# Scratch storage and ordering of the ScalarE squares for the token-major RMS norms in a two-layer DiT block

A Trainium2 kernel in raw Bass, reviewed for correctness before it was run.

## The reference

~~~python
import jax, jax.numpy as jnp
from jax import lax
import numpy as np
D_MODEL = 2048
BATCH = 1
SEQ = 256
DEPTH = 2
GRID_W = 64
CTX_LEN = 256
N_MIXERS = 2
N_HEADS = 16
N_KV_HEADS = 4
HEAD_DIM = D_MODEL // N_HEADS
KV_GROUP = N_HEADS // N_KV_HEADS
KV_DIM = N_KV_HEADS * HEAD_DIM
QKV_DIM = D_MODEL + 2 * KV_DIM
ROPE_THETA = 10000.0
Q_BLOCK = 128
N_FOURIER_GROUPS = 8
FOURIER_GROUP_DIM = D_MODEL // N_FOURIER_GROUPS
D_FF = 4 * D_MODEL
N_MOD = 6
EPS = 1e-6
N_ATTN_LAYERS = (DEPTH + N_MIXERS - 1) // N_MIXERS
N_FOURIER_LAYERS = DEPTH // N_MIXERS
kernel_name = "hybrid_gqa_fourier_dit_block"
def rms_norm(x, g):
    xf = x.astype(jnp.float32)
    y = xf * lax.rsqrt(jnp.mean(xf * xf, axis=-1, keepdims=True) + EPS)
    return (y * g.astype(jnp.float32)).astype(x.dtype)
def modulate(h, shift, scale):
    return h * (1 + scale) + shift
def axial_rope_angles(n_tokens):
    rows = n_tokens // GRID_W
    row = jnp.broadcast_to(jnp.arange(rows)[:, None], (rows, GRID_W)).reshape(-1)
    col = jnp.broadcast_to(jnp.arange(GRID_W)[None, :], (rows, GRID_W)).reshape(-1)
    n_freq = HEAD_DIM // 4
    inv_freq = ROPE_THETA ** (-jnp.arange(n_freq, dtype=jnp.float32) / n_freq)
    ang = jnp.concatenate([row.astype(jnp.float32)[:, None] * inv_freq,
                           col.astype(jnp.float32)[:, None] * inv_freq], axis=-1)
    return jnp.cos(ang), jnp.sin(ang)
def apply_rope(x, cos, sin):
    xp = x.astype(jnp.float32).reshape(x.shape[:-1] + (HEAD_DIM // 2, 2))
    x0, x1 = xp[..., 0], xp[..., 1]
    c = cos[None, :, None, :]
    s = sin[None, :, None, :]
    out = jnp.stack([x0 * c - x1 * s, x0 * s + x1 * c], axis=-1)
    return out.reshape(x.shape).astype(x.dtype)
def project_kv(h, w_kv, k_gain):
    b, n, _ = h.shape
    kv = h @ w_kv
    k, v = jnp.split(kv, 2, axis=-1)
    k = rms_norm(k.reshape(b, n, N_KV_HEADS, HEAD_DIM), k_gain)
    v = v.reshape(b, n, N_KV_HEADS, HEAD_DIM)
    return k, v
def project_qkv(h, w_qkv, q_gain, k_gain):
    b, n, _ = h.shape
    q = rms_norm((h @ w_qkv[:, :D_MODEL]).reshape(b, n, N_HEADS, HEAD_DIM), q_gain)
    k, v = project_kv(h, w_qkv[:, D_MODEL:], k_gain)
    return q, k, v
def latent_attention(q_lat, k_lat, v_lat, k_ctx, v_ctx):
    b, s = q_lat.shape[:2]
    n_blocks = s // Q_BLOCK
    qb = jnp.moveaxis(q_lat.reshape(b, n_blocks, Q_BLOCK, N_KV_HEADS, KV_GROUP, HEAD_DIM), 1, 0)
    scale = HEAD_DIM ** -0.5
    def one_block(q):
        logits = jnp.concatenate([
            jnp.einsum('bqkgd,bskd->bkgqs', q, k_lat),
            jnp.einsum('bqkgd,bskd->bkgqs', q, k_ctx)], axis=-1).astype(jnp.float32) * scale
        p = jax.nn.softmax(logits, axis=-1).astype(v_lat.dtype)
        return (jnp.einsum('bkgqs,bskd->bqkgd', p[..., :s], v_lat)
                + jnp.einsum('bkgqs,bskd->bqkgd', p[..., s:], v_ctx))
    o = lax.map(one_block, qb)
    return jnp.moveaxis(o, 0, 1).reshape(b, s, D_MODEL)
def context_attention(q_ctx, k_ctx, v_ctx):
    b, l = q_ctx.shape[:2]
    q = q_ctx.reshape(b, l, N_KV_HEADS, KV_GROUP, HEAD_DIM)
    logits = jnp.einsum('bqkgd,bskd->bkgqs', q, k_ctx).astype(jnp.float32) * (HEAD_DIM ** -0.5)
    p = jax.nn.softmax(logits, axis=-1).astype(v_ctx.dtype)
    return jnp.einsum('bkgqs,bskd->bqkgd', p, v_ctx).reshape(b, l, D_MODEL)
def fourier_mix(h, w_o):
    b, n, _ = h.shape
    hg = h.astype(jnp.float32).reshape(b, n, N_FOURIER_GROUPS, FOURIER_GROUP_DIM)
    y = jnp.fft.fftn(hg, axes=(1, 3), norm="ortho").real
    return y.reshape(b, n, D_MODEL).astype(h.dtype) @ w_o
def sq_relu_mlp(h, w1, w2):
    return jnp.square(jax.nn.relu(h @ w1)) @ w2
def setup_inputs(seed: int = 0) -> dict:
    key = jax.random.key(seed)
    ks = jax.random.split(key, 16)
    f32 = jnp.float32
    def normal(k, shape, std):
        return jax.random.normal(k, shape, f32) * std
    return {
        "x": normal(ks[0], (BATCH, SEQ, D_MODEL), 1.0),
        "c": normal(ks[1], (BATCH, D_MODEL), 1.0),
        "ctx": normal(ks[2], (BATCH, CTX_LEN, D_MODEL), 1.0),
        "c_ctx": normal(ks[3], (D_MODEL,), 1.0),
        "ada_w": normal(ks[4], (DEPTH, D_MODEL, N_MOD * D_MODEL), 0.02),
        "ada_b": normal(ks[5], (DEPTH, N_MOD * D_MODEL), 0.05),
        "norm_mix_g": 1.0 + normal(ks[6], (DEPTH, D_MODEL), 0.02),
        "norm_mlp_g": 1.0 + normal(ks[7], (DEPTH, D_MODEL), 0.02),
        "attn_w_qkv": normal(ks[8], (N_ATTN_LAYERS, D_MODEL, QKV_DIM), D_MODEL ** -0.5),
        "attn_q_norm_g": 1.0 + normal(ks[9], (N_ATTN_LAYERS, HEAD_DIM), 0.02),
        "attn_k_norm_g": 1.0 + normal(ks[10], (N_ATTN_LAYERS, HEAD_DIM), 0.02),
        "attn_w_o": normal(ks[11], (N_ATTN_LAYERS, D_MODEL, D_MODEL), D_MODEL ** -0.5),
        "fourier_w_o": normal(ks[12], (N_FOURIER_LAYERS, D_MODEL, D_MODEL), D_MODEL ** -0.5),
        "mlp_w1": normal(ks[13], (DEPTH, D_MODEL, D_FF), D_MODEL ** -0.5),
        "mlp_w2": normal(ks[14], (DEPTH, D_FF, D_MODEL), D_FF ** -0.5),
        "final_norm_g": 1.0 + normal(ks[15], (D_MODEL,), 0.02),
    }
def reference(x, c, ctx, c_ctx, ada_w, ada_b, norm_mix_g, norm_mlp_g, attn_w_qkv, attn_q_norm_g,
              attn_k_norm_g, attn_w_o, fourier_w_o, mlp_w1, mlp_w2, final_norm_g):
    cos, sin = axial_rope_angles(x.shape[1])
    silu_c = jax.nn.silu(c)
    silu_cc = jax.nn.silu(c_ctx)
    for i in range(DEPTH):
        mixer = i % N_MIXERS
        j = i // N_MIXERS
        ctx_read_later = any(l % N_MIXERS == 0 for l in range(i + 1, DEPTH))
        mod_lat = (silu_c @ ada_w[i] + ada_b[i])[:, None, :]
        sh1, sc1, g1, sh2, sc2, g2 = jnp.split(mod_lat, N_MOD, axis=-1)
        mod_ctx = silu_cc @ ada_w[i] + ada_b[i]
        csh1, csc1, cg1, csh2, csc2, cg2 = jnp.split(mod_ctx, N_MOD, axis=-1)
        h_lat = modulate(rms_norm(x, norm_mix_g[i]), sh1, sc1)
        if mixer == 0 or ctx_read_later:
            h_ctx = modulate(rms_norm(ctx, norm_mix_g[i]), csh1, csc1)
        if mixer == 0:
            q_l, k_l, v_l = project_qkv(h_lat, attn_w_qkv[j], attn_q_norm_g[j], attn_k_norm_g[j])
            q_l = apply_rope(q_l, cos, sin)
            k_l = apply_rope(k_l, cos, sin)
            if ctx_read_later:
                q_c, k_c, v_c = project_qkv(h_ctx, attn_w_qkv[j], attn_q_norm_g[j], attn_k_norm_g[j])
                o_ctx = context_attention(q_c, k_c, v_c) @ attn_w_o[j]
            else:
                k_c, v_c = project_kv(h_ctx, attn_w_qkv[j][:, D_MODEL:], attn_k_norm_g[j])
            o_lat = latent_attention(q_l, k_l, v_l, k_c, v_c) @ attn_w_o[j]
        else:
            o_lat = fourier_mix(h_lat, fourier_w_o[j])
            if ctx_read_later:
                o_ctx = fourier_mix(h_ctx, fourier_w_o[j])
        x = x + g1 * o_lat
        x = x + g2 * sq_relu_mlp(modulate(rms_norm(x, norm_mlp_g[i]), sh2, sc2), mlp_w1[i], mlp_w2[i])
        if ctx_read_later:
            ctx = ctx + cg1 * o_ctx
            ctx = ctx + cg2 * sq_relu_mlp(modulate(rms_norm(ctx, norm_mlp_g[i]), csh2, csc2),
                                          mlp_w1[i], mlp_w2[i])
    return rms_norm(x, final_norm_g)
_drawn_inputs = setup_inputs
def setup_inputs(seed=0):
    import zlib
    import numpy as np
    out = dict(_drawn_inputs(seed))
    spreads = {}
    factors = {'norm_mix_g': 8.0,
     'norm_mlp_g': 2.786,
     'attn_q_norm_g': 8.0,
     'attn_k_norm_g': 8.0,
     'final_norm_g': 2.774}
    for name, (base, spread) in spreads.items():
        noise = np.random.default_rng([zlib.crc32(name.encode()), seed]).standard_normal(out[name].shape)
        drawn = base * np.exp(spread * noise) if base else spread * noise
        out[name] = __import__('jax').numpy.asarray(drawn.astype(out[name].dtype))
    for name, factor in factors.items():
        out[name] = (out[name] * factor).astype(out[name].dtype)
    return out
~~~

## The kernel before

This version failed with a data race:

~~~text
RaceCondition: Single-core race (core 0)
WRITE(junk_100) without proper synchronization with prior op WRITE(junk_100) which is Activation instruction #350, but this WRITE is only synchronized with Activation instructions through #349.
Prior Instruction I-1998 : ACT Activation wait:S[x_blk]>=1 out=[dt.float32@junk_100_set:[[512, 128], [1, 512]], dt.float32@ss_67_set:[[8, 128], [1, 1]]] in=[dt.float32@x_tm_49_set:[[4096, 128], [1, 512]], 0, 1, 0] func=ActivationFunctionType.Square  update:S[sq_done]++1
Current Instruction I-2000 : ACT Activation wait:S[x_blk]>=2 out=[dt.float32@junk_100_set:[[512, 128], [1, 512]], dt.float32@ss_67_set+1:[[8, 128], [1, 1]]] in=[dt.float32@x_tm_49_set+512:[[4096, 128], [1, 512]], 0, 1, 0] func=ActivationFunctionType.Square  update:S[sq_done]++1
~~~

Parts that the change does not touch are left out, as marked.

~~~python
from contextlib import ExitStack
import numpy as np
import concourse.bass as bass
from concourse import mybir
F32 = mybir.dt.float32
F32R = mybir.dt.float32r
ALU = mybir.AluOpType
ACT = mybir.ActivationFunctionType
AX_X = mybir.AxisListType.X
P = 128
D = 2048
KT = D // P
T = 256
HEADS, KV_HEADS, HD = 16, 4, 128
D_FF = 8192
FT = D_FF // P
GRID_W = 64
EPS = 1e-6
ROOT_D = float(D) ** 0.5
ROOT_HD = float(HD) ** 0.5
SCALE = float(HD) ** -0.5
NC = 1024
RAW = 3
SPLIT = 4
LOOKAHEAD = 4
START = 2 * KT
P_KV = START
P_Q = P_KV + 8
P_WO = (P_Q + 16, P_Q + 160)
P_UP = (P_WO[0] + 16, P_WO[1] + 16)
P_DOWN = (P_UP[0] + 64, P_UP[1] + 64)
N_PIECES = P_DOWN[1] + 64
LAST_SLICE = 2 * N_PIECES
SUMS = [(0, 2), (0, 3), (0, 4), (1, 0), (1, 1), (0, 5), (1, 3), (1, 2), (1, 4), (1, 5)]
ROWS = {0: 0, 5: 1, 7: 2, 9: 3}
COLS = {1: 0, 2: 1, 3: 2, 4: 3, 6: 4, 8: 5}
UP_STEPS = {0: (4, 5, 6), 1: (9,)}
def step_slices(l):
    if l == 0:
        return {44 * j + (12 * t) // 5: (v, t) for j, v in enumerate(UP_STEPS[0]) for t in range(KT)}
    return {6 * t: (9, t) for t in range(KT)}
def turns(l):
    return {42: 4, 82: 5, 122: 6} if l == 0 else {106: 9}
V_C, V_CC, V_MIX, V_MLP, V_FIN, V_QG, V_KG = 0, 16, 32, 64, 96, 112, 113
N_MISC = 114
def layer_block(nc, x, c, ctx_in, c_ctx, ada_w, ada_b, norm_mix_g, norm_mlp_g, w_qkv, q_g, k_g, w_o,
                fourier_w, w1, w2, final_g, ident_in, swap_in, rope_in, dft_in, out):
    stack = ExitStack()
    base = [(nc.sbuf_base + 31) // 32 * 32]
    def place(name, shape, dt, at):
        return nc.alloc_sbuf_tensor_at(name, shape, dt, offset=at)
    def sb(name, shape, dt=F32):
        at = base[0]
        base[0] += (int(np.prod(shape[1:])) * 4 + 31) // 32 * 32
        return place(name, shape, dt, at)
    x_tm = sb("x_tm", [P, 2, D])
    hh_at = base[0]
    hh = sb("hh", [P, KT, 2, T], F32R)
    xT = place("xT", [P, KT, 2, T], F32, hh_at)[:, :, 1, :]
    h_hi, h_lo = hh[:, :, 0, :], hh[:, :, 1, :]
    shared = base[0]
    base[0] += 65536
    raw = sb("raw", [P, RAW, 2, NC])
    w_hi = sb("w_hi", [P, SPLIT, NC], F32R)
    w_lo = sb("w_lo", [P, SPLIT, NC], F32R)
    ada_raw = sb("ada_raw", [P, 2, D])
    base_ada_sum = base[0]
    ada_sum = sb("ada_sum", [P, D])
    g_row = sb("g_row", [P, D])
    ident = sb("ident", [P, P])
    ones = sb("ones", [P, P])
    swap = sb("swap", [P, P])
    bias_col = sb("bias_col", [P, 192])
    mod_col = sb("mod_col", [P, 192])
    misc = sb("misc", [P, N_MISC])
    silu = sb("silu", [P, KT, 2])
    sig = sb("sig", [P, 32])
    start_sum = sb("start_sum", [P, 2 * KT, 2])
    ss = sb("ss", [P, 8])
    rstd = sb("rstd", [P, 2, 2])
    tick = sb("tick", [P, 4])
    modc_col = sb("modc_col", [P, 32])
    a_col = sb("a_col", [P, 6, KT])
    rms = sb("rms", [P, 2, T])
    eps_col = sb("eps_col", [P, 3])
    assert base[0] <= nc.sbuf_usable_end, base[0]
    c_rows = place("c_rows", [P, 2, D], F32, shared + 16384)
    ctxT = place("ctxT", [P, KT, T], F32, shared + 32768)
    vec_rows = place("vec_rows", [P, 3, P], F32, shared + 59392)
    start_rows = place("start_rows", [4, 2 * D], F32, shared)
    silu4 = place("silu4", [P, KT, P], F32R, base_ada_sum)
    sq = place("sq", [P, 2, 2, T], F32, shared + 49152)
    tn = place("tn", [P, 2, 2, T], F32, shared + 53248)
    hc_hi = place("hc_hi", [P, KT, T], F32R, shared)
    hc_lo = place("hc_lo", [P, KT, T], F32R, shared + 16384)
    qT = place("qT", [P, HEADS, T], F32, shared)
    prob = place("prob", [P, 3, 2 * T], F32, shared + 16384)
    probT = place("probT", [P, 2, 4, T], F32, shared + 22528)
    kT = place("kT", [P, KV_HEADS, 2 * T], F32, shared + 32768)
    vS = place("vS", [P, 4, KV_HEADS * HD], F32, shared + 40960)
    hsq = place("hsq", [P, 2, 2 * T], F32, shared + 49152)
    hrms = place("hrms", [P, 2 * T], F32, shared + 53248)
    hrot = place("hrot", [P, 2 * T], F32, shared + 55296)
    rope = place("rope", [P, 2, T], F32, shared + 57344)
    nmax = place("nmax", [P, 32, 4], F32, shared + 60928)
    u = place("u", [P, FT, T], F32, shared)
    z_hi = place("z_hi", [P, 2, 2, 2 * T], F32R, shared)
    z_lo = place("z_lo", [P, 2, 2, 2 * T], F32R, shared + 8192)
    dft = place("dft", [P, 2, 3 * T], F32, shared + 16384)
    dft_hi = place("dft_hi", [P, 2, 3 * T], F32R, shared + 22528)
    dft_lo = place("dft_lo", [P, 2, 3 * T], F32R, shared + 28672)
    gated = place("gated", [P, 2, 512], F32, shared)
    junk = place("junk", [P, 512], F32, shared + 4096)
    late_row = place("late_row", [P, D], F32, shared + 8192)
    y_rows = place("y_rows", [P, 2, D], F32, shared + 16384)
    hT = place("hT", [P, 4, 2, T], F32, shared + 36864)
    xn = place("xn", [P, 2, D], F32, shared + 49152)
    ps = stack.enter_context(nc.psum_tensor("ps", [P, 8, 512], F32))
    def sem(name):
        return stack.enter_context(nc.semaphore(name))
    raw_in = [sem(f"raw_in{i}") for i in range(RAW)]
    ada_in = [sem(f"ada_in{i}") for i in range(2)]
    small_in = sem("small_in")
    x_in = sem("x_in")
    ctx_rows_in = sem("ctx_rows_in")
    dft_in_sem = sem("dft_in_sem")
    ones_set = sem("ones_set")
    silu4_zero = sem("silu4_zero")
    silu4_ready = sem("silu4_ready")
    start_out = sem("start_out")
    start_T = sem("start_T")
    col_T = sem("col_T")
    row_T = sem("row_T")
    row_ready = sem("row_ready")
    bias_in = sem("bias_in")
    biased = sem("biased")
    hi_ready = sem("hi_ready")
    lo_ready = sem("lo_ready")
    slice_done = sem("slice_done")
    ada_used = sem("ada_used")
    mod_ready = sem("mod_ready")
    vec_T = sem("vec_T")
    vec_ready = sem("vec_ready")
    sig_ready = sem("sig_ready")
    silu_ready = sem("silu_ready")
    start_mods = sem("start_mods")
    a_ready = sem("a_ready")
    rows_T = sem("rows_T")
    rows_out = sem("rows_out")
    sq_ready = sem("sq_ready")
    sq_used = sem("sq_used")
    rms_ready = sem("rms_ready")
    eps_set = sem("eps_set")
    hrms_ready = sem("hrms_ready")
    t_ready = sem("t_ready")
    mod_done = sem("mod_done")
    hhi_ready = sem("hhi_ready")
    h_ready = sem("h_ready")
    k_out = sem("k_out")
    v_out = sem("v_out")
    q_out = sem("q_out")
    hsq_ready = sem("hsq_ready")
    hss_ready = sem("hss_ready")
    dve_step = sem("dve_step")
    hnorm_ready = sem("hnorm_ready")
    hswap_ready = sem("hswap_ready")
    head_ready = sem("head_ready")
    score_ready = sem("score_ready")
    max_ready = sem("max_ready")
    exp_ready = sem("exp_ready")
    prob_ready = sem("prob_ready")
    probT_ready = sem("probT_ready")
    probT_out = sem("probT_out")
    pv_ready = sem("pv_ready")
    o_hi_ready = sem("o_hi_ready")
    o_ready = sem("o_ready")
    bank_full = sem("bank_full")
    gated_ready = sem("gated_ready")
    x_blk = sem("x_blk")
    sq_done = sem("sq_done")
    ss_ready = sem("ss_ready")
    root_ready = sem("root_ready")
    xn_ready = sem("xn_ready")
    xT_ready = sem("xT_ready")
    hT_ready = sem("hT_ready")
    h16_ready = sem("h16_ready")
    hl_ready = sem("hl_ready")
    b_out = sem("b_out")
    ab_ready = sem("ab_ready")
    relu_ready = sem("relu_ready")
    u_ready = sem("u_ready")
    ticked = sem("ticked")
    uhi_ready = sem("uhi_ready")
    ulo_ready = sem("ulo_ready")
    fin_in = sem("fin_in")
    dft_hi_ready = sem("dft_hi_ready")
    dft_ready = sem("dft_ready")
    z_mm = sem("z_mm")
    zhi_ready = sem("zhi_ready")
    z_ready = sem("z_ready")
    y_mm = sem("y_mm")
    yhi_ready = sem("yhi_ready")
    y_ready = sem("y_ready")
    fin_out = sem("fin_out")
    out_done = sem("out_done")
    wqkv_v = w_qkv[0].rearrange("(q k p) n -> q p k n", p=P, k=2)
    wo_v = (w_o[0].rearrange("(k p) (h n) -> k p h n", p=P, h=2), fourier_w[0].rearrange("(k p) (h n) -> k p h n", p=P, h=2))
    w1_v = [w1[l].rearrange("(q k p) (b n) -> b q p k n", p=P, k=4, n=512) for l in range(2)]
    w2_v = [w2[l].rearrange("(k p) (h n) -> k p h n", p=P, h=2) for l in range(2)]
    ada_v = [ada_w[l].rearrange("(t p) (m n) -> m t p n", p=P, n=D) for l in range(2)]
    block = stack.enter_context(nc.Block())
    @block.sync
    def _(sp):
        def load_piece(piece, src):
            if piece >= RAW:
                sp.wait_ge(lo_ready, 2 * (piece - RAW) + 2)
            sp.dma_start(raw[:, piece % RAW, :, :], src).then_inc(raw_in[piece % RAW], 16)
        for n in range(START):
            load_piece(n, ada_v[0][n // KT, n % KT].rearrange("p (k n) -> p k n", k=2))
        for q in range(8):
            load_piece(P_KV + q, wqkv_v[q, :, :, D:D + NC])
        for b in range(2):
            for q in range(8):
                load_piece(P_Q + 8 * b + q, wqkv_v[q, :, :, b * NC:(b + 1) * NC])
        for l in range(2):
            for k in range(KT):
                load_piece(P_WO[l] + k, wo_v[l][k])
            for b in range(16):
                for q in range(4):
                    sp_dst = raw[:, (P_UP[l] + 4 * b + q) % RAW, :, :].rearrange("p h (k n) -> p (h k) n", k=2)
                    sp.wait_ge(lo_ready, 2 * (P_UP[l] + 4 * b + q - RAW) + 2)
                    sp.dma_start(sp_dst, w1_v[l][b, q]).then_inc(raw_in[(P_UP[l] + 4 * b + q) % RAW], 16)
            for k in range(FT):
                load_piece(P_DOWN[l] + k, w2_v[l][k])
        sp.wait_ge(out_done, 16 * 8)
    @block.gpsimd
    def _(pool):
        def load_ada(n, src):
            if n >= 2:
                pool.wait_ge(ada_used, n - 1)
            pool.dma_start(ada_raw[:, n % 2, :], src).then_inc(ada_in[n % 2], 16)
        nc.gpsimd.memset(tick[:, 0:2], 0.0).then_inc(ticked, 1)
        for i, (lay, m) in enumerate(SUMS):
            for t in range(KT):
                load_ada(16 * i + t, ada_v[lay][m, t])
    @block.scalar
    def _(act):
        def split_hi(s):
            piece = s // 2
            act.wait_ge(raw_in[piece % RAW], 16 * (piece // RAW + 1))
            if s >= SPLIT:
                act.wait_ge(slice_done, s - SPLIT + 1)
            act.activation(w_hi[:, s % SPLIT, :], raw[:, piece % RAW, s % 2, :], ACT.Copy).then_inc(hi_ready, 1)
        def split_block(first, hook=None, pieces=8):
            for p in range(pieces):
                if hook:
                    hook(p)
                for s in (first + 2 * p + LOOKAHEAD, first + 2 * p + 1 + LOOKAHEAD):
                    split_hi(s)
        def square_pair(n, i, src):
            if 8 * n + i >= 2:
                act.wait_ge(sq_used, 8 * n + i - 1)
            act.activation(sq[:, i % 2], src[:, 2 * i:2 * i + 2, :], ACT.Square).then_inc(sq_ready, 1)
        def root(n, bank, slot):
            act.wait_ge(sq_used, 8 * n + 8)
            act.activation(rms[:, slot, :], ps[:, bank, 0:T], ACT.Sqrt, bias=eps_col[:, 0:1]).then_inc(rms_ready, 1)
        act.dma_start(vec_rows[0:96, 0, :], ada_b[0].rearrange("(t p) -> t p", p=P)).then_inc(small_in, 16)
        act.dma_start(vec_rows[0:96, 1, :], ada_b[1].rearrange("(t p) -> t p", p=P)).then_inc(small_in, 16)
        for r, n, v in ((V_C, 16, c[0]), (V_CC, 16, c_ctx), (V_FIN, 16, final_g), (V_QG, 1, q_g[0]), (V_KG, 1, k_g[0])):
            act.dma_start(vec_rows[r:r + n, 2, :], v.rearrange("(t p) -> t p", p=P)).then_inc(small_in, 16)
        act.dma_start(vec_rows[V_MIX:V_MIX + 32, 2, :], norm_mix_g.rearrange("l (t p) -> (l t) p", p=P)).then_inc(small_in, 16)
        act.dma_start(vec_rows[V_MLP:V_MLP + 32, 2, :], norm_mlp_g.rearrange("l (t p) -> (l t) p", p=P)).then_inc(small_in, 16)
        act.dma_start(ident[:, :], ident_in).then_inc(small_in, 16)
        act.dma_start(swap[:, :], swap_in).then_inc(small_in, 16)
        act.dma_start(g_row[0:1, :], ada_b[0:1, 2 * D:3 * D]).then_inc(bias_in, 16)
        act.dma_start(rope[:, :, :], rope_in.rearrange("a p t -> p a t")).then_inc(small_in, 16)
        act.dma_start(x_tm[:, :, :], x[0].rearrange("(a p) d -> p a d", p=P)).then_inc(x_in, 16)
        act.dma_start(c_rows[:, :, :], ctx_in[0].rearrange("(a p) d -> p a d", p=P)).then_inc(ctx_rows_in, 16)
        act.wait_ge(vec_ready, 3)
        act.activation(sig[:, :], misc[:, 0:32], ACT.Sigmoid).then_inc(sig_ready, 1)
        act.wait_ge(eps_set, 3)
        act.wait_ge(silu_ready, 1)
        act.wait_ge(silu4_zero, 1)
        act.activation(silu4[:, :, 0:4:2], silu[:, :, :], ACT.Copy).then_inc(silu4_ready, 1)
        def start_rows_out(m):
            act.wait_ge(slice_done, 32 * (m + 1))
            act.activation(start_rows[:, m * D:(m + 1) * D], ps[0:4, 4:8, :].rearrange("p b n -> p (b n)"),
                           ACT.Copy).then_inc(start_out, 1)
        def start_hook(n):
            if n == 16:
                act.wait_ge(rows_T, 16)
                start_rows_out(0)
            if n >= 16:
                st = (n - 16) // 8
                if n % 8 == 0:
                    act.wait_ge(rows_out, 8 * st + 8)
                square_pair(st, n % 8, (xT, ctxT)[st])
        for s in range(LOOKAHEAD):
            split_hi(s)
        split_block(0, start_hook, pieces=START)
        start_rows_out(1)
        root(0, 2, 0)
        root(1, 3, 1)
        def both(i):
            for n, dst, shift in ((0, h_hi, mod_col), (1, hc_hi, modc_col)):
                c0 = 2 * i + n
                act.wait_ge(t_ready, c0 + 1)
                for k in range(2):
                    kt = 2 * i + k
                    act.activation(tn[:, n, k], tn[:, n, k], ACT.Identity, bias=shift[:, kt:kt + 1],
                                   scale=a_col[:, n, kt:kt + 1]).then_inc(mod_done, 1)
                act.wait_ge(mod_done, 2 * (c0 + 1))
                act.activation(dst[:, 2 * i:2 * i + 2, :], tn[:, n], ACT.Copy).then_inc(hhi_ready, 1)
        act.wait_ge(a_ready, 2)
        both(0)
        split_block(2 * P_KV, lambda p: both(p + 1) if p < 7 else None)
        act.wait_ge(slice_done, 2 * P_Q)
        for g in range(KV_HEADS):
            act.activation(kT[:, g, :], ps[:, g, :], ACT.Copy).then_inc(k_out, 1)
        def row_out(i, blocks, bank0):
            for b in blocks:
                act.wait_ge(row_T, 4 * ROWS[i] + b + 1)
                act.activation(g_row[:, 512 * b:512 * (b + 1)], ps[:, bank0 + b, :], ACT.Copy).then_inc(row_ready, 1)
        row_out(0, range(4), 4)
        def head_src(r):
            return kT[:, r, :] if r < 4 else qT[:, 2 * (r - 4):2 * (r - 4) + 2, :].rearrange("p a t -> p (a t)")
        def head_square(r):
            if r < 4:
                act.wait_ge(k_out, 4)
            else:
                act.wait_ge(q_out, 4 if r < 8 else 8)
            if r >= 2:
                act.wait_ge(hss_ready, r - 1)
            act.activation(hsq[:, r % 2, :], head_src(r), ACT.Square).then_inc(hsq_ready, 1)
        def head_root(r, bank):
            act.wait_ge(hss_ready, r + 1)
            if r:
                act.wait_ge(hnorm_ready, r)
            act.activation(hrms[:, :], ps[:, bank, :], ACT.Sqrt, bias=eps_col[:, 1:2]).then_inc(hrms_ready, 1)
        def head_hook(r0, bank):
            return lambda p: head_square(r0 + p // 2) if p % 2 == 0 else head_root(r0 + p // 2, bank)
        split_block(2 * P_Q, head_hook(0, 5))
        for b in range(2):
            act.wait_ge(slice_done, 2 * P_Q + 16 * (b + 1))
            for i in range(4):
                act.activation(qT[:, 8 * b + 2 * i:8 * b + 2 * i + 2, :].rearrange("p a t -> p (a t)"),
                               ps[:, 4 * b + i, :], ACT.Copy).then_inc(q_out, 1)
            if b == 0:
                split_block(2 * P_Q + 16, head_hook(4, 1))
        for n in range(37):
            if n < 32:
                act.wait_ge(max_ready, n + 1)
                if n >= 3:
                    act.wait_ge(probT_ready, n - 2)
                act.activation(prob[:, n % 3, :], ps[:, n % 3, :], ACT.Exp, bias=nmax[:, n, 1:2], scale=SCALE,
                               accum_out=nmax[:, n, 2:3]).then_inc(exp_ready, 1)
            if n % 3 == 1 and n <= 10:
                head_square(8 + n // 3)
            if n % 3 == 2 and n <= 11:
                head_root(8 + n // 3, 7)
            m = n - 2
            if 0 <= m < 32:
                h, qt = m // 2, m % 2
                act.wait_ge(probT_ready, m + 1)
                if h >= 2:
                    act.wait_ge(pv_ready, h - 1)
                act.activation(probT[:, h % 2, :, qt * P:(qt + 1) * P],
                               ps[:, 3 + m % 2, :].rearrange("p (s q) -> p s q", s=4), ACT.Copy).then_inc(probT_out, 1)
            if n >= 5 and n % 2 == 1:
                h = (n - 5) // 2
                act.wait_ge(pv_ready, h + 1)
                act.activation(h_hi[:, h, :], ps[:, 5 + h % 2, 0:T], ACT.Copy).then_inc(o_hi_ready, 1)
        def square_bank(q, j):
            act.wait_ge(x_blk, 8 * q + j + 1)
            act.activation(junk[:, :], x_tm[:, j // 4, 512 * (j % 4):512 * (j % 4 + 1)], ACT.Square,
                           accum_out=ss[:, j:j + 1]).then_inc(sq_done, 1)
        def root_of(q, tt):
            act.wait_ge(ss_ready, 2 * q + tt + 1)
            act.activation(rstd[:, tt, 1:2], rstd[:, tt, 0:1], ACT.Sqrt, bias=eps_col[:, 2:3],
                           scale=1.0 / D).then_inc(root_ready, 1)
        def modulate(q, i, bank, shift, gained):
            act.wait_ge(xT_ready, 8 * q + i + 1)
            if i == 0:
                act.wait_ge(a_ready, gained)
            if 8 * q + i >= 4:
                act.wait_ge(hl_ready, 8 * q + i - 3)
            for k in range(2):
                kt = 2 * i + k
                act.activation(hT[:, i % 4, k, :], ps[:, bank, k * T:(k + 1) * T], ACT.Identity, bias=shift[:, kt:kt + 1],
                               scale=a_col[:, q + 2, kt:kt + 1]).then_inc(hT_ready, 1)
        def stage_end(q, next_first):
            for j in range(4):
                square_bank(q, j)
            root_of(q, 0)
            square_bank(q, 4)
            square_bank(q, 5)
            if next_first:
                split_hi(next_first)
            square_bank(q, 6)
            square_bank(q, 7)
            root_of(q, 1)
        for l in range(2):
            if l == 1:
                act.wait_ge(ulo_ready, 32)
                act.dma_start(dft[:, :, :], dft_in.rearrange("(k p) n -> p k n", p=P)).then_inc(dft_in_sem, 16)
                split_hi(2 * P_WO[1] + 1)
                act.wait_ge(dft_in_sem, 16)
                act.activation(dft_hi[:, :, :], dft[:, :, :], ACT.Copy).then_inc(dft_hi_ready, 1)
                shift = mod_col[:, 96:112]
                for i in range(2):
                    modulate(1, i, 6 + i % 2, shift, 4)
                for g in range(9):
                    if g < 8:
                        for nt in range(2):
                            act.wait_ge(z_mm, 2 * g + nt + 1)
                            if g >= 2:
                                act.wait_ge(y_mm, g - 1)
                            act.activation(z_hi[:, g % 2, nt, :], ps[:, 2 * (g % 2) + nt, :], ACT.Copy).then_inc(zhi_ready, 1)
                    if g + 2 < 8:
                        modulate(1, g + 2, 6 + g % 2, shift, 4)
                    if g == 0:
                        row_out(7, range(2), 4)
                    if g >= 1:
                        act.wait_ge(y_mm, g)
                        act.activation(h_hi[:, 2 * g - 2:2 * g, :], ps[:, 4 + (g - 1) % 2, :].rearrange("p (a t) -> p a t", a=2),
                                       ACT.Copy, scale=1.0 / T).then_inc(yhi_ready, 1)
                row_out(7, range(2, 4), 4)
                split_hi(2 * P_WO[1] + 2)
                split_hi(2 * P_WO[1] + 3)
            first = 2 * P_WO[l]
            for s in range(28):
                split_hi(first + s + LOOKAHEAD)
            q = 2 * l
            stage_end(q, 2 * P_UP[l])
            first = 2 * P_UP[l]
            shift = mod_col[:, 96 * l + 48:96 * l + 64]
            split_hi(first + 1)
            modulate(q, 0, 4, shift, 3 + 2 * l)
            split_hi(first + 2)
            modulate(q, 1, 5, shift, 3 + 2 * l)
            split_hi(first + 3)
            modulate(q, 2, 6, shift, 3 + 2 * l)
            def b_half(blk):
                bank0 = 4 * (blk % 2)
                rows = u[:, 4 * blk:4 * blk + 4, :]
                act.wait_ge(slice_done, 2 * P_UP[l] + 8 * (blk + 1))
                act.activation(rows, ps[:, bank0:bank0 + 4, T:2 * T], ACT.Copy).then_inc(b_out, 1)
            def relu_square(blk):
                rows = u[:, 4 * blk:4 * blk + 4, :]
                act.wait_ge(ab_ready, 16 * l + blk + 1)
                act.activation(rows, rows, ACT.Relu).then_inc(relu_ready, 1)
                act.wait_ge(relu_ready, 16 * l + blk + 1)
                act.activation(rows, rows, ACT.Square).then_inc(u_ready, 1)
            for s in range(128):
                blk, p = s // 8, s % 8
                if blk == 0 and p < 5:
                    modulate(q, p + 3, 4 + (p + 3) % 4, shift, 3 + 2 * l)
                if blk and p == 0:
                    b_half(blk - 1)
                if s < 124:
                    split_hi(first + s + LOOKAHEAD)
                if blk and p == 1:
                    relu_square(blk - 1)
                if l == 0 and s == 46:
                    act.dma_start(g_row[0:1, :], ada_b[0:1, 5 * D:6 * D]).then_inc(bias_in, 16)
                if l == 1 and s == 8:
                    act.dma_start(g_row[0:1, :], ada_b[1:2, 5 * D:6 * D]).then_inc(bias_in, 16)
                if s in turns(l) and turns(l)[s] in ROWS:
                    row_out(turns(l)[s], range(4), 4 * ((blk + 1) % 2))
            first = 2 * P_DOWN[l]
            def u_hi(i):
                if i < 8:
                    act.wait_ge(slice_done, first - 8 + i + 1)
                else:
                    act.wait_ge(slice_done, first + 4 * (i - 8) + 4)
                slot = 2 * (i % 8)
                act.activation(h_hi[:, slot:slot + 2, :], u[:, 2 * i:2 * i + 2, :], ACT.Copy).then_inc(uhi_ready, 1)
            act.wait_ge(u_ready, 16 * l + 15)
            for i in range(3):
                u_hi(i)
            split_hi(first)
            split_hi(first + 1)
            b_half(15)
            split_hi(first + 2)
            relu_square(15)
            split_hi(first + 3)
            for s in range(124):
                if s % 4 == 0 and s // 4 + 3 < 32:
                    if s // 4 + 3 == 30:
                        act.wait_ge(u_ready, 16 * l + 16)
                    u_hi(s // 4 + 3)
                split_hi(first + s + LOOKAHEAD)
                if l == 0 and s == 80:
                    act.wait_ge(ulo_ready, 8)
                    act.dma_start(late_row[0:1, :], ada_b[1:2, 2 * D:3 * D]).then_inc(bias_in, 16)
                if l == 1 and s == 80:
                    act.wait_ge(ulo_ready, 32 + 8)
                    act.dma_start(late_row[:, :], final_g.partition_broadcast(P)).then_inc(fin_in, 16)
            stage_end(2 * l + 1, 2 * P_WO[1] if l == 0 else None)
        for tt in range(2):
            for b in range(4):
                act.wait_ge(fin_out, 4 * tt + b + 1)
                act.dma_start(out[0, tt * P:(tt + 1) * P, 512 * b:512 * (b + 1)],
                              y_rows[:, tt, 512 * b:512 * (b + 1)]).then_inc(out_done, 16)
    @block.vector
    def _(dve):
        def split_lo(s):
            dve.wait_ge(hi_ready, s + 1)
            nc.vector.tensor_tensor(w_lo[:, s % SPLIT, :], raw[:, s // 2 % RAW, s % 2, :],
                                    w_hi[:, s % SPLIT, :].bitcast(F32), ALU.subtract).then_inc(lo_ready, 1)
        def ada_step(v, t):
            n = KT * v + t
            dve.wait_ge(ada_in[n % 2], 16 * (n // 2 + 1))
            if t == 0 and v - 1 in ROWS:
                dve.wait_ge(row_T, 4 * ROWS[v - 1] + 4)
            if n > 0:
                dve.wait_ge(ada_used, n)
            col = silu[:, t, 0:1]
            if t == 0:
                ins = nc.vector.tensor_scalar(ada_sum[:, :], ada_raw[:, n % 2, :], col, None, ALU.mult)
            else:
                ins = nc.vector.scalar_tensor_tensor(ada_sum[:, :], ada_raw[:, n % 2, :], col, ada_sum[:, :],
                                                     ALU.mult, ALU.add)
            ins.then_inc(ada_used, 1)
        def add_bias(v, row):
            dve.wait_ge(ada_used, KT * v + KT)
            dve.wait_ge(bias_in, 16 * (ROWS[v] + 1))
            nc.vector.tensor_tensor(ada_sum[0:1, :], ada_sum[0:1, :], row[0:1, :], ALU.add).then_inc(biased, 1)
        def take_col(v, bank):
            lay, m = SUMS[v]
            col = 96 * lay + 16 * m
            dve.wait_ge(col_T, COLS[v] + 1)
            nc.vector.tensor_tensor(mod_col[:, col:col + 16], ps[:, bank, 0:16], bias_col[:, col:col + 16],
                                    ALU.add).then_inc(mod_ready, 1)
        def gain(n, g0, scale_cols, wait):
            dve.wait_ge(*wait)
            nc.vector.scalar_tensor_tensor(a_col[:, n, :], scale_cols, 1.0, misc[:, g0:g0 + KT], ALU.add,
                                           ALU.mult).then_inc(dve_step, 1)
            steps[0] += 1
            dve.wait_ge(dve_step, steps[0])
            nc.vector.tensor_scalar(a_col[:, n, :], a_col[:, n, :], ROOT_D, None, ALU.mult).then_inc(a_ready, 1)
        def gain_tm(q, g0, col, v):
            dve.wait_ge(mod_ready, COLS[v] + 1)
            nc.vector.scalar_tensor_tensor(a_col[:, q + 2, :], mod_col[:, col:col + 16], 1.0, misc[:, g0:g0 + KT], ALU.add,
                                           ALU.mult).then_inc(a_ready, 1)
        steps = [0]
        lowered = {}
        def step(ins):
            ins.then_inc(dve_step, 1)
            steps[0] += 1
            dve.wait_ge(dve_step, steps[0])
        def invert_rms(n, slot):
            dve.wait_ge(rms_ready, n + 1)
            step(nc.vector.reciprocal(rms[:, slot, :], rms[:, slot, :]))
        def normalise(i, src, slot, r):
            if slot in lowered:
                dve.wait_ge(h_ready, lowered[slot])
            nc.vector.tensor_tensor(tn[:, slot], src[:, 2 * i:2 * i + 2, :],
                                    rms[:, r:r + 1, :].to_broadcast([P, 2, T]), ALU.mult).then_inc(t_ready, 1)
        def lower(c0, i, slot, hi, lo):
            lowered[slot] = c0 + 1
            dve.wait_ge(hhi_ready, c0 + 1)
            nc.vector.tensor_tensor(lo[:, 2 * i:2 * i + 2, :], tn[:, slot],
                                    hi[:, 2 * i:2 * i + 2, :].bitcast(F32), ALU.subtract).then_inc(h_ready, 1)
        def split_block(first, hook=None, ada=None, pieces=8):
            for p in range(pieces):
                if hook:
                    hook(p)
                if ada:
                    ada(p)
                for s in (first + 2 * p + LOOKAHEAD, first + 2 * p + 1 + LOOKAHEAD):
                    split_lo(s)
        nc.vector.memset(silu4[:, :, :].bitcast(F32), 0.0).then_inc(silu4_zero, 1)
        nc.vector.memset(ones[:, :], 1.0).then_inc(ones_set, 1)
        nc.vector.memset(eps_col[:, 0:1], EPS * D).then_inc(eps_set, 1)
# ... lines 576 to 681 left out
        def gate_bank(q, j):
# ... lines 683 to 691 left out
            dve.wait_ge(gated_ready, 8 * q + j + 1)
            nc.vector.tensor_tensor(x_tm[:, tt, cols], x_tm[:, tt, cols], gated[:, j % 2, :], ALU.add).then_inc(x_blk, 1)
        def total(q, tt):
            dve.wait_ge(sq_done, 8 * q + 4 * tt + 4)
            nc.vector.tensor_reduce(rstd[:, tt, 0:1], ss[:, 4 * tt:4 * tt + 4], AX_X, ALU.add).then_inc(ss_ready, 1)
        def invert(q, tt):
            dve.wait_ge(root_ready, 2 * q + tt + 1)
            step(nc.vector.reciprocal(rstd[:, tt, 1:2], rstd[:, tt, 1:2]))
        def normed(q, tt, b):
            cols = slice(512 * b, 512 * (b + 1))
            nc.vector.tensor_scalar(xn[:, tt, cols], x_tm[:, tt, cols], rstd[:, tt, 1:2], None, ALU.mult).then_inc(xn_ready, 1)
        def h_split(q, i):
            c0 = 8 * q + i
# ... lines 705 to 821 left out
        for tt in range(2):
            for b in range(4):
                cols = slice(512 * b, 512 * (b + 1))
                nc.vector.scalar_tensor_tensor(y_rows[:, tt, cols], x_tm[:, tt, cols], rstd[:, tt, 1:2], late_row[:, cols],
                                               ALU.mult, ALU.mult).then_inc(fin_out, 1)
    @block.tensor
    def _(pe):
# ... lines 829 to 904 left out
        def turn_rows(v):
# ... lines 906 to 910 left out
            if v >= 2:
                pe.wait_ge(rows_out, v - 1)
            src = x_tm if v < 8 else c_rows
            for k in range(2):
                for tt in range(2):
# ... lines 916 to 1145 left out
_INS = ["x", "c", "ctx", "c_ctx", "ada_w", "ada_b", "norm_mix_g", "norm_mlp_g", "attn_w_qkv", "attn_q_norm_g",
        "attn_k_norm_g", "attn_w_o", "fourier_w_o", "mlp_w1", "mlp_w2", "final_norm_g"]
def kernel(**inputs):
# ... lines 1149 to 1154 left out
    for name in _INS:
        a = _np.ascontiguousarray(inputs[name])
        arrays[f"in_{name}"] = a
        args.append(nc.dram_tensor(f"in_{name}", a.shape, _mybir.dt.from_np(a.dtype), kind="ExternalInput").ap())
    for name, a in zip(("ident", "swap", "rope", "dft"), constants()):
        arrays[f"const_{name}"] = a
        args.append(nc.dram_tensor(f"const_{name}", a.shape, _mybir.dt.from_np(a.dtype), kind="ExternalInput").ap())
    args.append(nc.dram_tensor("out_0", (1, T, D), _mybir.dt.float32, kind="ExternalOutput").ap())
# ... lines 1163 to 1166 left out
~~~

## The change

At each stage end, ScalarE squares eight 512-column banks of the residual and keeps only the row sums, so the elementwise squares go to a discard buffer. The change gives that buffer two slots. Each square also waits for the one two places earlier to complete. Writes to a slot are then ordered, while two squares can still be in flight.

~~~diff
--- before.py
+++ after.py
@@ -109,9 +109,9 @@
     dft = place("dft", [P, 2, 3 * T], F32, shared + 16384)
     dft_hi = place("dft_hi", [P, 2, 3 * T], F32R, shared + 22528)
     dft_lo = place("dft_lo", [P, 2, 3 * T], F32R, shared + 28672)
     gated = place("gated", [P, 2, 512], F32, shared)
-    junk = place("junk", [P, 512], F32, shared + 4096)
+    junk = place("junk", [P, 2, 512], F32, shared + 4096)
     late_row = place("late_row", [P, D], F32, shared + 8192)
     y_rows = place("y_rows", [P, 2, D], F32, shared + 16384)
     hT = place("hT", [P, 4, 2, T], F32, shared + 36864)
     xn = place("xn", [P, 2, D], F32, shared + 49152)
@@ -371,9 +371,11 @@
                 act.wait_ge(pv_ready, h + 1)
                 act.activation(h_hi[:, h, :], ps[:, 5 + h % 2, 0:T], ACT.Copy).then_inc(o_hi_ready, 1)
         def square_bank(q, j):
             act.wait_ge(x_blk, 8 * q + j + 1)
-            act.activation(junk[:, :], x_tm[:, j // 4, 512 * (j % 4):512 * (j % 4 + 1)], ACT.Square,
+            if 8 * q + j >= 2:
+                act.wait_ge(sq_done, 8 * q + j - 1)
+            act.activation(junk[:, j % 2, :], x_tm[:, j // 4, 512 * (j % 4):512 * (j % 4 + 1)], ACT.Square,
                            accum_out=ss[:, j:j + 1]).then_inc(sq_done, 1)
         def root_of(q, tt):
             act.wait_ge(ss_ready, 2 * q + tt + 1)
             act.activation(rstd[:, tt, 1:2], rstd[:, tt, 0:1], ACT.Sqrt, bias=eps_col[:, 2:3],
~~~

## The check

The check is the build for the chip, then a run in the instruction-level simulator with its race detector on. The run must end, and the outputs must be finite and agree with the reference within bounds. The ways it can end:

A. it passes
B. a data race: two accesses to the same memory (SBUF, PSUM or DRAM) that nothing orders, a PSUM bank conflict among them
C. a semaphore race: a wait that different increments can meet, or an increment or clear that is not ordered with a wait and can change what the wait sees
D. deadlock or hang: instructions wait on each other for ever, whether the build finds the cycle, the simulator stops, or the run times out
E. NaN or inf turns up in an output or on the way
F. wrong values: finite, but they differ from the reference by more than the check allows
G. a read of memory that was never written or still holds another tile's data, or an access out of bounds
H. the build refuses the kernel: no space, an operand or instruction that the hardware rules do not allow, or a check of the builder such as low-precision accumulation
I. the chip stops the program with an error

## The review, before the run

**The changed buffer.** `junk` is now `[P, 2, 512]` fp32, 4096 bytes, at `shared + 4096` to `shared + 8192`. `gated` ends at 4096 and `late_row` starts at 8192, so its neighbours are clear. The added half also lies over `qT` rows 6–7, `u` rows 6–7 and the second half of `z_hi[1]`.
- Stage 0: `x_blk` follows the output projection, so the attention's uses of `qT` are over.
- Stages 1 and 3: `x_blk` follows the down projection, which consumed `u` through `uhi_ready` and `ulo_ready`.
- Stage 2: the Fourier layer's matmuls ahead of its output projection have already consumed `z_hi`.
- Later ACT writes over `junk`: `root_of(q, 1)` waits `ss_ready`, and DVE's `total` waits `sq_done` for all eight squares.

**The new wait.** With n = 8q + j, slot j % 2 equals n % 2 because 8q is even. The slot's last writer is square n−2, and `sq_done >= n-1` covers squares 0 to n−2. Trips n = 0 and 1 use different slots and skip the wait. At n = 8, `sq_done >= 7` was already met. ACT alone increments `sq_done`, and the Trainium skill's "PSUM — Partial Sum Buffer" gives ScalarE a strict FIFO queue. The wait needs only earlier ACT work, so it cannot block itself. The reported write-after-write is closed.

**Neighbours found safe.**
- `ss`: columns are distinct within a stage. Reuse follows `total` through `ss_ready`.
- `rstd`: root, reciprocal and normalise are chained by `root_ready` and `dve_step`.
- `hT`: four slots, and `hl_ready >= 8q+i-3` covers the previous user.
- `late_row`: the loads wait `ulo_ready` for 8 or 40, which frees `u` rows 0–15.
- `u_hi`: the `slice_done` thresholds match two rows per step and four slices per pair.

**Code not reached before.** The earlier run stopped at the second square of stage 0. The up projections, the Fourier layer and the final norm lie after that point, and much of their DVE and PE code is not shown.

**Least trusted place: the modulation steps inside the first up projection.** `step_slices(0)` puts step t of the j-th vector at `44 * j + (12 * t) // 5`. The last steps fall at 36, 80 and 88 + 36 = 124. `turns(0)` is `{42: 4, 82: 5, 122: 6}`. Vectors 4 and 5 finish 6 and 2 slices before their turns, but vector 6 has its final step two slices after its turn.

If PE and DVE use the same slice index as ACT, this is a cycle:
- PE's turn at 122 needs all 16 steps of vector 6, so `ada_used` must reach 112.
- DVE's step 15 is at iteration 124, behind `split_lo(first + 127)` of iteration 123.
- That needs ACT's `split_hi(first + 127)`, which waits `slice_done` for relative slice 123.
- PE cannot finish slice 123 while it waits at 122.

If DVE also calls `take_col(6, …)` at 122, it blocks itself before its own step at 124.

A uniform index shift does not obviously help. Vector 5 starts at 44 and must follow the turn of vector 4 at 42, because `ada_step` waits `row_T` only for row vectors. The start therefore allows a shift of at most two. The end of vector 6 needs at least two, with the opposite order inside the iteration. Only special handling in the hidden DVE or PE code would avoid the stall.

**Numerics and build.** The change leaves the computed values alone. Shapes and dtypes are legal, and the shared region does not grow.

A second unordered access in the unexercised code is the next risk. A pass requires the hidden turn code to delay vector 6.

Chances: A 29%, B 18%, C 3%, D 41%, E 1%, F 4%, G 2%, H 1%, I 1%.

Forecast: D.

## The result

The version deadlocked.

~~~text
DeadlockException: Deadlock detected!
simulate(): machine quiescent with 43 timeline(s) still parked — deadlock:
  core 0 I-1022: parked on SemWait { wait: SyncWait { sync_type: semaphore, id: 122, ant_name: Some("ada_used"), wait_mode: sem_ge_imm, wait_value: Some(112), wait_reg: None }, receive_overhead_ns: 8 }
  core 0 I-12246: parked on DeviceAcquire { device: Engine { engine: PE, component: WAIT_STAGE }, role: OTHER, parts: DeviceParts { mask: 65535, mode: 0 } }
  core 0 I-12246: parked on SemWait { wait: SyncWait { sync_type: semaphore, id: 122, ant_name: Some("ada_used"), wait_mode: sem_ge_imm, wait_value: Some(112), wait_reg: None }, receive_overhead_ns: 29 }
  core 0 I-12247: parked on DeviceAcquire { device: Engine { engine: PE, component: WAIT_STAGE }, role: OTHER, parts: DeviceParts { mask: 65535, mode: 0 } }
  core 0 I-12248: parked on DeviceAcquire { device: Engine { engine: PE, component: WAIT_STAGE }, role: OTHER, parts: DeviceParts { mask: 65535, mode: 0 } }
  core 0 I-12249: parked on DeviceAcquire { device: Engine { engine: PE, component: WAIT_STAGE }, role: OTHER, parts: DeviceParts { mask: 65535, mode: 0 } }
  core 0 I-12250: parked on DeviceAcquire { device: Engine { engine: PE, component: WAIT_STAGE }, role: OTHER, parts: DeviceParts { mask: 65535, mode: 0 } }
  core 0 I-12251: parked on DeviceAcquire { device: Engine { engine: PE, component: WAIT_STAGE }, role: OTHER, parts: DeviceParts { mask: 65535, mode: 0 } }
  core 0 I-12252: parked on DeviceAcquire { device: Engine { engine: PE, component: WAIT_STAGE }, role: OTHER, parts: DeviceParts { mask: 65535, mode: 0 } }
  core 0 I-12253: parked on DeviceAcquire { device: Engine { engine: PE, component: WAIT_STAGE }, role: OTHER, parts: DeviceParts { mask: 65535, mode: 0 } }
  core 0 I-12254: parked on DeviceAcquire { device: Engine { engine: PE, component: ISSUE_QUEUE }, role: OTHER, parts: DeviceParts { mask: 65535, mode: 0 } }
  core 0 I-2534: parked on SemWait { wait: SyncWait { sync_type: semaphore, id: 121, ant_name: Some("slice_done"), wait_mode: sem_ge_imm, wait_value: Some(268), wait_reg: None }, receive_overhead_ns: 8 }
  core 0 I-2536: parked on DeviceAcquire { device: Engine { engine: Activation, component: WAIT_STAGE }, role: OTHER, parts: DeviceParts { mask: 65535, mode: 0 } }
  core 0 I-382: parked on SemWait { wait: SyncWait { sync_type: semaphore, id: 120, ant_name: Some("lo_ready"), wait_mode: sem_ge_imm, wait_value: Some(272), wait_reg: None }, receive_overhead_ns: 0 }
[cut]
~~~

## The repair

A later version passed the same check. Against the failing version:

~~~diff
--- before.py
+++ after.py
@@ -31,19 +31,19 @@
 P_DOWN = (P_UP[0] + 64, P_UP[1] + 64)
 N_PIECES = P_DOWN[1] + 64
 LAST_SLICE = 2 * N_PIECES
 SUMS = [(0, 2), (0, 3), (0, 4), (1, 0), (1, 1), (0, 5), (1, 3), (1, 2), (1, 4), (1, 5)]
 ROWS = {0: 0, 5: 1, 7: 2, 9: 3}
 COLS = {1: 0, 2: 1, 3: 2, 4: 3, 6: 4, 8: 5}
 UP_STEPS = {0: (4, 5, 6), 1: (9,)}
 def step_slices(l):
     if l == 0:
-        return {44 * j + (12 * t) // 5: (v, t) for j, v in enumerate(UP_STEPS[0]) for t in range(KT)}
+        return {(0, 44, 85)[j] + (12 * t) // 5: (v, t) for j, v in enumerate(UP_STEPS[0]) for t in range(KT)}
     return {6 * t: (9, t) for t in range(KT)}
 def turns(l):
     return {42: 4, 82: 5, 122: 6} if l == 0 else {106: 9}
 V_C, V_CC, V_MIX, V_MLP, V_FIN, V_QG, V_KG = 0, 16, 32, 64, 96, 112, 113
 N_MISC = 114
 def layer_block(nc, x, c, ctx_in, c_ctx, ada_w, ada_b, norm_mix_g, norm_mlp_g, w_qkv, q_g, k_g, w_o,
                 fourier_w, w1, w2, final_g, ident_in, swap_in, rope_in, dft_in, out):
     stack = ExitStack()
     base = [(nc.sbuf_base + 31) // 32 * 32]
~~~

## Why

The two-slot `junk` and its `sq_done` wait are not the cause. The earlier version stopped at the second square of stage 0. This run went on into the up projection of layer 0 and met a fault that was already in `step_slices(0)` and `turns(0)`.

**The arithmetic.** `P_UP[0]` is 72, so `first` is 144, and `P_DOWN[0]` is 136. The third vector of `UP_STEPS[0]` is vector 6. Its steps have the keys `44 * j + (12 * t) // 5` with j = 2. Step 14 falls at 88 + 33 = 121 and step 15 at 88 + 36 = 124. `turns(0)` places the turn of vector 6 at 122. A complete vector 6 means `ada_used` = 16 × 7 = 112, which is the value in the message.

**Placing the parked instructions.**
- ACT waits `slice_done` for 268. `split_hi(s)` waits `s - SPLIT + 1`, so s = 271 = `first` + 127, which trip 123 of ACT's 128-slice loop issues. `u_hi(3)` also waits for 268, but it comes later in ACT's stream.
- `split_hi(270)` stands before it and needed 267. So `slice_done` is exactly 267: relative slices 0 to 122 are done and 123 is not.
- PE's I-12246 waits `ada_used` for 112. In PE's order it therefore stands after the end of slice 122 and before the end of slice 123. That fits a turn at 122.
- I-1022 waits for the same 112. `load_ada(113)` on GpSimd waits `n - 1` = 112, and the number lies between SP's I-382 and ACT's I-1998 of the earlier run. If so, `load_ada(112)` has passed its wait for 111, and `ada_used` is exactly 111. Only (6, 15) is missing.
- SP's I-382 waits `lo_ready` for 272. That is `2 * (piece - RAW) + 2` with piece 138, `P_DOWN[0] + 2`. It needs slice 271 lowered.

**The cycle.** PE's turn precedes the end of slice 123 in PE's stream and needs DVE's step (6, 15). DVE's step has key 124, which comes after `split_lo(271)` if DVE's left-out loop uses ACT's slice index, and `split_lo(271)` waits `hi_ready` for 272. ACT's `split_hi(271)` would supply that, but it waits for slice 123, which PE has not finished. GpSimd and SP are only held up behind this.

**The repair.** The one changed line gives the three vectors the starts `(0, 44, 85)`. Vector 6's last step moves from 124 to 85 + 36 = 121, before its turn. Its first step, at 85, still follows vector 5's turn at 82. `ada_step` also waits `row_T` for 4 × 1 + 4 = 8 before it overwrites `ada_sum`. Vector 5's keys end at 80, so no keys collide. No wait is removed; the producer is put ahead of its consumer, so this is a cure. The repaired version passed.

**Not settled.** The list is cut and DVE's entry is not shown. DVE may be held at `split_lo(271)`, or at a `take_col` for vector 6 in trip 122 if its left-out loop places one there. Both come before key 124, so the cycle closes either way. Whether a start of 86 or 87 would also work depends on the left-out DVE and PE code and is not run.

## On a chip

Yes, it would hang on a chip too: the program order of each engine and the semaphore thresholds form the cycle, and no timing breaks it. This rests on the printed code, on the simulator's report where PE and DVE code is left out, and on the Trainium skill's "Debugging Trainium Hangs", which lists an unsatisfiable set of semaphore waits among the causes of kernel hangs, ended by the execution timeout. No run on a chip is shown.

## The review in hindsight

The review was right. The deciding step was to compare the two tables it could read: "The last steps fall at 36, 80 and 88 + 36 = 124" against a turn at 122. It then followed the dependency through `split_lo`, `split_hi` and `slice_done` back to PE.

It also looked past the edited lines to the code that the earlier race had kept from running, and that is where the fault lay. Its threshold of 112 and its blocked `split_hi(first + 127)` both appear in the message, the latter as the wait for 268.

It held back on one condition, "If PE and DVE use the same slice index as ACT", because those loops were left out. The run bears that out for PE: `slice_done` stood at 267, with slice 122 finished and slice 123 not.

No real flaw shows.

## What to carry to other kernels

Where side work is spread over the trips of a main loop by a table, compute the last key of every group and compare it with the trip that consumes the group; two groups on time do not vouch for the third. A late producer becomes a deadlock when the engine that produces it needs, for its next trips, progress from the engine that waits. When an edit removes an early failure, trace the code after the old stopping point as well, since the run that failed early did not test it.
